# A change to a kernel

A Trainium2 kernel in raw Bass. Each change is traced through the code before it is run; then its result is given, and at the end why.

## The inputs

From the reference program:

~~~python
D_MODEL = 1024
BATCH = 1
SEQ = 1024
DEPTH = 2
CHUNK = 64
Q_BLOCK = 128
RMS_EPS = 1e-6
ROPE_BASE = 10000.0
RET_HEADS = 8
RET_QK_DIM = D_MODEL // RET_HEADS
RET_V_DIM = 2 * RET_QK_DIM
RET_QK_WIDTH = RET_HEADS * RET_QK_DIM
RET_WIDTH = RET_HEADS * RET_V_DIM
RET_IN = 2 * RET_QK_WIDTH + 2 * RET_WIDTH
MLA_HEADS = 8
MLA_NOPE = 128
MLA_ROPE = 64
MLA_V = 128
MLA_WIDTH = MLA_HEADS * MLA_V
Q_LORA = 384
KV_LORA = 256
MLA_IN = Q_LORA + MLA_WIDTH
DEPTH_2 = 1
N_MIXERS = 2
D_FF = 4 * D_MODEL
EPS = 1e-6
GLA_HEADS = 4
GLA_DK = D_MODEL // 2
GLA_DV = D_MODEL
GLA_HEAD_K = GLA_DK // GLA_HEADS
GLA_HEAD_V = GLA_DV // GLA_HEADS
GLA_GATE_RANK = 16
GLA_GATE_NORM = 16.0
GLA_CHUNK = 64
GLA_IN = 2 * GLA_DK + 2 * GLA_DV + GLA_GATE_RANK
FOX_HEADS = 16
FOX_HEAD_DIM = D_MODEL // FOX_HEADS
FOX_BLOCK = 128
FOX_IN = 3 * D_MODEL + FOX_HEADS + D_MODEL
_drawn_inputs = setup_inputs
def setup_inputs(seed=0):
    out = dict(first_inputs(seed))
    for name, value in second_inputs(seed + 1).items():
        if name != "x":
            out[name + "_2"] = value
    return out
def setup_inputs(seed=0):
    import zlib
    import numpy as np
    out = dict(_drawn_inputs(seed))
    spreads = {}
    factors = {'g_kv': 3.085,
     'g_kv_lat': 2.745,
     'g_pre_b': 2.803,
     'g_q_lat': 4.146,
     'g_post_b': 4.077,
     'l0_b_gk_2': 3.667,
     'l0_g_onorm_2': 9.0,
     'l0_norm_ffn_2': 3.868}
    for name, (base, spread) in spreads.items():
        noise = np.random.default_rng([zlib.crc32(name.encode()), seed]).standard_normal(out[name].shape)
        drawn = base * np.exp(spread * noise) if base else spread * noise
        out[name] = __import__('jax').numpy.asarray(drawn.astype(out[name].dtype))
    for name, factor in factors.items():
        out[name] = (out[name] * factor).astype(out[name].dtype)
    return out
~~~

## The kernel

This version passes the check below. Parts that the changes do not touch are left out, as marked.

~~~python
import math
import collections
import functools
import itertools
from contextlib import ExitStack
import concourse.bass as bass
import numpy as np
from concourse import mybir
F32 = mybir.dt.float32
F32R = mybir.dt.float32r
BF16 = mybir.dt.bfloat16
U32 = mybir.dt.uint32
# ... lines 13 to 16 left out
P = 128
SEQ = 1024
DM = 1024
NT = SEQ // P
KT = DM // P
HALF = 512
# ... lines 23 to 25 left out
RV = 2 * RQK
RET_CHUNK = 64
RET_W = RET_HEADS * RV
MLA_HEADS = 8
NOPE, MROPE, MV = 128, 64, 128
Q_LORA, KV_LORA = 384, 256
GLA_HEADS = 4
# ... lines 33 to 39 stand in the diff
    out = {}
    out["identity"] = np.eye(P, dtype=f)
    def rotary(width):
        half = width // 2
        inv = (f(10000.0) ** (-np.arange(half, dtype=f) / f(half))).astype(f)
        ang = np.arange(SEQ, dtype=f)[:, None] * inv[None, :]
        lay = lambda a: np.ascontiguousarray(a.astype(f).reshape(NT, P, half).transpose(1, 0, 2))
        return lay(np.cos(ang)), lay(np.sin(ang))
    out["cos_ret"], out["sin_ret"] = rotary(RQK)
    out["cos_mla"], out["sin_mla"] = rotary(MROPE)
    log_g = np.log(1.0 - np.exp2(-5.0 - np.arange(RET_HEADS, dtype=np.float64)))
    pos = np.arange(P)
    m, c = pos[:, None], pos[None, :]
    sees = (m // RET_CHUNK) <= (c // RET_CHUNK)
    dec = np.where(sees[None], np.exp(log_g[:, None, None] * (np.abs(m - c) - (c + 1))[None]), 0.0) * RQK ** -0.5
    out["ret_decay"] = np.ascontiguousarray(dec.transpose(1, 0, 2).astype(f))
    out["ret_xi"] = np.exp(log_g[None, :] * (pos[:, None] + 1)).astype(f)
    out["ret_zeta"] = (np.exp(log_g[None, :] * (P - 1 - pos[:, None])) * RQK ** -0.5).astype(f)
# ... lines 58 to 86 left out
    return np.ascontiguousarray(np.concatenate([uk, uq], axis=0).transpose(2, 1, 0, 3))
# ... lines 88 to 98 left out
    return np.ascontiguousarray(np.concatenate([row_tiles(w_uv).reshape(P, 4, HALF), rotary_columns(w_uq)], axis=1))
def retention_and_latents(nc, place, x, x_cols, gain_in, w_wide, w_narrow, gated, w, gain, g_post, x_next, g_kv, g_pre, w_lat, w_gate, g_lat,
# ... lines 101 to 105 left out
    KB = 1024
    with ExitStack() as ctx:
        def bank(name):
            return ctx.enter_context(nc.psum_tensor(name, [P, HALF], F32))
        sems = []
        def sem(name):
            sems.append(ctx.enter_context(nc.semaphore(name)))
# ... lines 113 to 143 left out
        oS = place("ra_oS", [P, 2, RV], F32, 195 * KB + 512)
# ... lines 145 to 154 left out
        def cols(t):
            src = staging if t < 2 else late_cols
# ... lines 157 to 167 left out
        KW = RET_W // P
# ... lines 169 to 177 left out
        gl = place("wa_gl", [P, 2, KW, P], F32R, 112 * KB)
# ... lines 179 to 202 left out
        with ExitStack() as first:
            def early_bank(name):
                return first.enter_context(nc.psum_tensor("ra_" + name, [P, HALF], F32))
            qkv_ps = [early_bank("qkv_ps0"), early_bank("qkv_ps1")]
            gate_ps, g_first, qkT_ps, s_ps, o_ps, k_ps = (
# ... lines 208 to 212 left out
        T_ps = [bank("la_T_ps0"), bank("la_T_ps1")]
# ... lines 214 to 255 left out
        block = ctx.enter_context(nc.Block())
# ... lines 257 to 271 left out
        def row_upper(act, kt):
            src, arrived, count = row_place(kt)
            act.wait_ge(arrived, count)
            act.activation(wh[kt][:, :], src, ACT.Copy, scale=gain[:, kt % n_gain:kt % n_gain + 1]).then_inc(wh_done, 1)
# ... lines 276 to 296 left out
        def _(sp):
# ... lines 298 to 319 left out
            def store(s, h, odd, t):
                sp.wait_ge(G_done, s + 1)
# ... lines 322 to 360 left out
            sp.dma_start(ident[:], con["identity"]).then_inc(ident_in, 16)
            for dst, name in ((rcos, "cos_ret"), (rsin, "sin_ret"), (xi, "ret_xi"), (zeta, "ret_zeta"), (carry, "ret_carry")):
                sp.dma_start(dst[:], con[name]).then_inc(con_in, 16)
            load_decay(0, 0)
            load_decay(1, 1)
            def load_row(kt):
                dst, arrived, _ = row_place(kt)
# ... lines 368 to 394 left out
            for t in range(NT):
# ... lines 396 to 399 left out
                if t in (4, 5):
                    dst = (gin, gin1)[t - 4]
# ... lines 402 to 421 left out
        def _(sp):
# ... lines 423 to 434 left out
            def load_row(kt):
                sp.wait_ge(wl_done, {9: 6, 10: 7, 11: 8, 12: 9, 13: 10, 14: 11, 15: 12}[kt])
                dst, arrived, _ = row_place(kt)
# ... lines 438 to 503 left out
        def _(act):
# ... lines 505 to 511 left out
            def first_upper(kt, half):
                act.wait_ge(first_in[half][kt // 2], 16)
                act.activation(wide[0][:, kt, half * HALF:(half + 1) * HALF], first_raw(kt, half), ACT.Copy,
                               scale=gain_in[:, kt:kt + 1]).then_inc(inh_done, 1)
# ... lines 516 to 623 left out
        def _(act):
# ... lines 625 to 631 left out
            def square_y(t, slot, stored):
# ... lines 633 to 635 left out
                act.activation(y[:, slot, :], y_ps[slot][:, :, :].rearrange("p a n -> p (a n)"), ACT.Square,
                               accum_out=sy[:, slot:slot + 1]).then_inc(sy_done, 1)
            def square_x(t):
# ... lines 639 to 645 left out
                act.activation(x_ps[:, :, :].rearrange("p a n -> p (a n)"), staging[:, t % 2, :], ACT.Square,
                               accum_out=ss[:, t:t + 1]).then_inc(ss_done, 1)
# ... lines 648 to 1278 left out
def attention(place, sems, banks, kv, cq, spare, gains, w_head, silu_gate, con, ident, staging, gated):
    kvh, kvl = kv
    cqh, cql = cq
    SCALE = (NOPE + MROPE) ** -0.5
    FAR = -1e30
    H = MLA_HEADS
    KB = 1024
# ... lines 1286 to 1319 left out
    s_ps, T_ps, j_ps, v_ps = banks
# ... lines 1321 to 1330 left out
    def groups(i):
# ... lines 1332 to 1389 left out
    def scalar(act, meanwhile):
# ... lines 1391 to 1405 left out
        def project_upper(h, u, g, first=False):
            act.wait_ge(j_mm, 4 * h + g + 1)
            dst, scale = ((qh, SCALE), (kh, 1.0))[g // 2]
            act.activation(dst[:, u, g % 2 * HALF:(g % 2 + 1) * HALF], project_bank(g, first)[:, :], ACT.Copy,
                           scale=scale).then_inc(jh_done, 1)
        def transposed_upper(h, i):
            for g, k0, nk in groups(i):
# ... lines 1413 to 1415 left out
                act.activation(pth[:, k0:k0 + nk, i % 2 * P:(i % 2 + 1) * P],
                               T_ps[g % 2][:, 0:nk * P].rearrange("p (k n) -> p k n", n=P), ACT.Copy).then_inc(Th_done, 1)
        def exponential(h, i, older):
# ... lines 1419 to 1422 left out
            act.activation(prob[:, i % 2, 0:w], s_ps[i % 2][:, :, :].rearrange("p a n -> p (a n)")[:, 0:w], ACT.Exp,
                           bias=nmax[:, i % 2:i % 2 + 1], accum_out=rsum[:, i % 2:i % 2 + 1]).then_inc(exp_done, 1)
# ... lines 1425 to 1448 left out
        def r_copy(t):
# ... lines 1450 to 1452 left out
            act.activation(qr[:, t % 2, :], (j_ps, v_ps)[t % 2][:, :], ACT.Copy, scale=SCALE).then_inc(qr_done, 1)
# ... lines 1454 to 1483 left out
        at = slice(*((2, 5), (0, 2))[part])
# ... lines 1485 to 1495 left out
        at = slice(half * HALF, (half + 1) * HALF)
        eng.wait_ge(rh_done, 2 * h + half + 1)
        eng.tensor_tensor(rl[:, at], twice[:, at], rh[:, at].bitcast(F32), ALU.subtract).then_inc(rl_done, 1)
    def gpsimd(pool):
# ... lines 1500 to 1503 left out
        pool.memset(late[0:1, :], FAR).then_inc(mask_done, 1)
# ... lines 1505 to 1541 left out
    def vector(dve, meanwhile):
        def project_lower(h, u, g, first=False):
            dve.wait_ge(jh_done, 4 * h + g + 1)
            at, bank = slice(g % 2 * HALF, (g % 2 + 1) * HALF), project_bank(g, first)
# ... lines 1546 to 1548 left out
            else:
                dve.tensor_tensor(kl[:, u, at], bank[:, :], kh[:, u, at].bitcast(F32), ALU.subtract).then_inc(jl_done, 1)
# ... lines 1551 to 1606 left out
    def tensor(pe, meanwhile):
# ... lines 1608 to 1612 left out
        def project(h, g, first=False):
# ... lines 1614 to 1621 left out
            for k in ks:
                src = k - 2 if g < 2 else k
# ... lines 1624 to 1692 left out
        for t in range(NT):
# ... lines 1694 to 1706 left out
            for k in range(4):
                last = pe.transpose(T_ps[t % 2][:, k * P:(k + 1) * P], rot[:, t % 2, k * P:(k + 1) * P], ident[:])
# ... lines 1709 to 1712 left out
        pe.wait_ge(mask_done, 1)
# ... lines 1714 to 1717 left out
        transposes(H - 1, NT - 1, 2)
        meanwhile(pe, 1)
        values(H - 1, 3, 1)
# ... lines 1721 to 1731 stand in the diff
    k, v = GLA_HEADS * GK, GLA_HEADS * GV
    qk = [w[:, :, i * k:(i + 1) * k].reshape(KT, P, GLA_HEADS, GK) for i in range(2)]
    vr = [w[:, :, 2 * k + i * v:2 * k + (i + 1) * v].reshape(KT, P, GLA_HEADS, GV) for i in range(2)]
# ... lines 1735 to 1747 stand in the diff
    qkh = place("gl_qkh", [P, KT, 2 * GK], F32R, 136 * KB)
    qkl = place("gl_qkl", [P, KT, 2 * GK], F32R, 180 * KB)
    vrh = place("gl_vrh", [P, KT, 2 * GV], F32R, 80 * KB)
    vrl = place("gl_vrl", [P, KT, 2 * GV], F32R, 96 * KB)
# ... lines 1752 to 1755 left out
    bias = place("gl_bias", [P, GLA_HEADS], F32, 79 * KB + 768)
    up_raw = place("gl_up_raw", [LOW, GK], F32, 79 * KB + 256)
    up_high = place("gl_up_high", [LOW, GK], F32R, 197 * KB)
    up = place("gl_up", [LOW, GK], F32R, 197 * KB + 512)
    parts = place("gl_parts", [LOW, 2], F32, 198 * KB)
    low_high = place("gl_low_high", [LOW, SEQ], F32R, 112 * KB)
# ... lines 1762 to 1768 stand in the diff
    k = place("gl_k", [P, SEQ], F32, 188 * KB)
# ... lines 1770 to 1782 stand in the diff
    j_ps, vr_ps, l_ps, T_ps, o_ps, k_ps = banks
    def sem(name):
        return sems("gl_" + name)
# ... lines 1786 to 1788 left out
    (ones_set, low_w_high, low_w_done, low_mm, low_high_done, low_done, up_high_done, up_done, wh_done, wl_done, z_mm, mn_done, d_done, e_done, ln_done, la_done, b_done, sub_done, exp_done,
     mul_done, qk_mm, qk_copied, vr_mm, silu_done, score_mm, part_done, mask_done, attend_mm, R_done,
     o_copied, sq_done, mo_done, ro_done, G_done) = (sem(n) for n in (
        "ones_set low_w_high low_w_done low_mm low_high_done low_done up_high_done up_done wh_done wl_done z_mm mn_done d_done e_done ln_done la_done b_done sub_done exp_done "
        "mul_done qk_mm qk_copied vr_mm silu_done score_mm part_done mask_done attend_mm R_done "
        "o_copied sq_done mo_done ro_done G_done").split())
    H = GLA_HEADS
    LAST = H * NT
    PIECES = 6
    def before(h, t, n):
        return (h, t - n) if t >= n else (h - 1, t - n + NT)
    def gates_of(h, half):
# ... lines 1801 to 1806 stand in the diff
        if i < 2:
            return qkh, qkl, range(4 * i, 4 * i + 4), 2 * GK
        return vrh, vrl, range(2 * (i - 2), 2 * (i - 2) + 2), 2 * GV
# ... lines 1810 to 1814 left out
    def sync(sp, meanwhile):
        def load_piece(h, i):
            sp.wait_ge(wl_done, PIECES * h + i - 1)
            _, _, rows, _ = piece_rows(i)
            src = w_qk if i < 2 else w_vr
            sp.dma_start(raw[:, i % 2, :], src[ds(h, 1), :, rows[0]:rows[-1] + 1, :].rearrange("a p k n -> p (a k n)"))\
# ... lines 1821 to 1824 left out
        def store(s, h, t):
            sp.wait_ge(G_done, s + 1)
            sp.dma_start(gated[t * P:(t + 1) * P, ds(h * GV, GV)], sr[:, t, :]).then_inc(g_out[t], 16)
# ... lines 1828 to 1847 left out
    def sync_early(sp, t):
        if t == 0:
            for dst, src in ((up_raw, w_up[:, 0:GK]), (bias, b_gk), (mask, masks), (parts, which)):
                sp.dma_start(dst[:], src).then_inc(con_in, 16)
# ... lines 1852 to 1882 left out
    def scalar(act, meanwhile):
# ... lines 1884 to 1889 left out
        def log_gates(h, half=None):
            at, count = gates_of(h, half)
            act.wait_ge(d_done, count)
            act.activation(mn[:, 1, at], mn[:, 1, at], ACT.Exp).then_inc(e_done, 1)
            act.wait_ge(e_done, count)
# ... lines 1895 to 1901 stand in the diff
                           ACT.Exp, scale=INV_NORM).then_inc(exp_done, 1)
        def qk_copy(h, g):
            act.wait_ge(qk_mm, 4 * h + g + 1)
            dst, scale = ((q, GK ** -0.5), (k, 1.0))[g % 2]
            act.activation(dst[:, g // 2 * HALF:(g // 2 + 1) * HALF], j_ps[:, g % 2, :], ACT.Copy,
                           scale=scale).then_inc(qk_copied, 1)
        def evacuate(s, h, t, older):
# ... lines 1909 to 1911 left out
            act.activation(v[:, t % 4, :], vr_ps[t % 2][:, 0:GV], ACT.Copy)
            if older:
                act.wait_ge(g_out[t], 16 * h)
            act.activation(sr[:, t, :], vr_ps[t % 2][:, GV:], ACT.Silu).then_inc(silu_done, 1)
        def output(s, t, older):
            act.wait_ge(attend_mm, s + 1)
            if older or t >= 2:
# ... lines 1919 to 1925 stand in the diff
                evacuate(s, h, t, older)
                if older or t >= 3:
                    _, tt = before(h, t, 3)
# ... lines 1929 to 1966 left out
    def gpsimd_early(pool):
# ... lines 1968 to 1970 left out
        pool.memset(ones[:], 1.0).then_inc(ones_set, 1)
    def gpsimd(pool):
        def rms_o(s, t):
            pool.wait_ge(sq_done, s + 1)
# ... lines 1975 to 2009 left out
    def vector(dve, meanwhile):
# ... lines 2011 to 2017 left out
        def split_gates(h, only=None):
# ... lines 2019 to 2028 left out
        def sum_gates(h, half=None):
# ... lines 2030 to 2033 left out
            for t in (range(NT) if half is None else range(BT * half, BT * half + BT)):
                at = slice(t * P, (t + 1) * P)
                last = dve.tensor_tensor_scan(b[:, at], ones[:, :], mn[:, 0, at], 0.0, ALU.mult, ALU.add)
            last.then_inc(b_done, 1)
        def exponents(h, c, older):
            dve.wait_ge(b_done, c + 1 if type(h) is int and h == 0 else h + 2)
# ... lines 2040 to 2068 stand in the diff
                dve.tensor_copy(R[:, :], k_ps[:, 0:GV]).then_inc(R_done, 1)
            else:
                dve.wait_ge(R_done, s)
                dve.scalar_tensor_tensor(R[:, :], R[:, :], last_decay[:, t:t + 1], k_ps[:, 0:GV],
                                         ALU.mult, ALU.add).then_inc(R_done, 1)
        def gate(s, t):
            dve.wait_ge(ro_done, s + 1)
            dve.wait_ge(silu_done, s + 1)
            dve.scalar_tensor_tensor(sr[:, t, :], oS[:, t % 2, :], ro[:, t % 2:t % 2 + 1], sr[:, t, :],
                                     ALU.mult, ALU.mult).then_inc(G_done, 1)
        def gather_weights(s, older):
            dve.wait_ge(score_mm, s + 1)
# ... lines 2081 to 2101 stand in the diff
                carry_state(s - 3, (t - 3) % NT, older)
            if older or t >= 4:
                gate(s - 4, (t - 4) % NT)
            if older or t >= 2:
# ... lines 2106 to 2157 left out
    def tensor(pe, meanwhile):
# ... lines 2159 to 2175 left out
        def gates(h, only=None):
# ... lines 2177 to 2190 left out
        def project_vr(s, h, t, older):
# ... lines 2192 to 2195 left out
            if older or t >= 2:
                pe.wait_ge(silu_done, s - 1)
            for r in range(KT):
                for i, (xx, w) in enumerate(((xl, vrh), (xh, vrl), (xh, vrh))):
                    last = pe.matmul(vr_ps[t % 2][:, :], xx[:, r, t * P:(t + 1) * P], w[:, r, :],
                                     start=(r == 0 and i == 0), stop=(r == KT - 1 and i == 2))
            last.then_inc(vr_mm, 1)
        def attend(s, t, older):
# ... lines 2204 to 2210 stand in the diff
                pe.matmul(o_ps[:, 0:GV], lv_rest[c][:, 0, at], R[:, :], start=False, stop=True)
            pe.matmul(k_ps[:, 0:GV], kt_[:, :], v[:, t % 4, :], start=True, stop=True).then_inc(attend_mm, 1)
        def scores(s, h, t, older):
            c, at = t // BT, slice(t % BT * P, (t % BT + 1) * P)
# ... lines 2215 to 2228 stand in the diff
                s = h * NT + t
                project_vr(s, h, t, older)
                if older or t >= 3:
# ... lines 2232 to 2240 left out
            if more:
                pe.wait_ge(mul_done, 2 * h + 2)
# ... lines 2243 to 2260 left out
        for s in range(LAST, LAST + 3):
            meanwhile(pe, s - LAST + NT)
            attend(s - 3, s % NT + NT - 3, 1)
# ... lines 2264 to 2270 stand in the diff
    KW = w.shape[0] // P
    xh, xl = xT
    y_ps, x_ps = banks
# ... lines 2274 to 2276 left out
    gh = [place(f"wb_gh{i}", [P, KW, P], F32R, row * KB) for i, row in enumerate((188, 64))]
    glo = [place(f"wb_gl{i}", [P, KW, P], F32R, row * KB) for i, row in enumerate((192, 68))]
    OWN = MLA_HEADS - 1
    gin = place("wb_gin", [P, OWN, P], F32, 72 * KB)
    first_gin = [place(f"wb_gin{t}", [P, OWN, P], F32, at_ * KB) for t, at_ in enumerate((16, 20))]
# ... lines 2282 to 2285 left out
    ss, ms, rms, sx, mx, rx = (place("wb_" + n, [P, 2], F32, SMALL + 32 * i)
                               for i, n in enumerate("ss ms rms sx mx rx".split()))
# ... lines 2288 to 2358 left out
        last = act.activation(gh[t % 2][:, 4 * half:n, :], g_place(t)[:, 4 * half:n, :], ACT.Copy)
# ... lines 2360 to 2363 left out
    def square_y(act, t):
        act.wait_ge(y_mm, t + 1)
        act.activation(xl[:, :, t * P:(t + 1) * P], y_ps[t % 2][:, :, :].rearrange("p a (k n) -> p (a k) n", n=P), ACT.Square,
                       accum_out=ss[:, t % 2:t % 2 + 1]).then_inc(ss_done, 1)
    def square_x(act, t):
        act.wait_ge(y_done, t + 1)
        act.activation(xl[:, :, t * P:(t + 1) * P], y[:, t % 2, :].rearrange("p (k n) -> p k n", k=KT), ACT.Square,
                       accum_out=sx[:, t % 2:t % 2 + 1]).then_inc(sx_done, 1)
# ... lines 2372 to 2418 left out
        last = dve.tensor_tensor(glo[t % 2][:, 4 * half:n, :], g_place(t)[:, 4 * half:n, :],
                                 gh[t % 2][:, 4 * half:n, :].bitcast(F32), ALU.subtract)
# ... lines 2421 to 2511 left out
def gla_closing(place, sems, banks, xT, w, gain, x, ident, neghalf, staging, arrived, x_next, gated, gl, wb):
    KB = 1024
    KW = w.shape[0] // P
    OWN = GV // P
    xh, xl = xT
    sr = gl.sr
    g_ps, y_ps, x_ps = banks
    WH_AT, WL_AT = [136, 180, 64, 132, 80, 84, 88, 92], [140, 184, 68, 188, 96, 100, 104, 108]
    wh = [place(f"wc_wh{kt}", [P, DM], F32R, WH_AT[kt] * KB) for kt in range(KW)]
# ... lines 2521 to 2527 stand in the diff
    SMALL = 198 * KB + 512 + 192
    sx, mx, rx = (place("wc_" + n, [P, 2], F32, SMALL + 32 * i) for i, n in enumerate(("sx", "mx", "rx")))
    def sem(name):
# ... lines 2531 to 2536 left out
    def load_row(sp, kt):
        if kt >= 2:
            sp.wait_ge(wl_done, kt - 1)
        else:
            sp.wait_ge(gl.wl_done, gl.pieces)
        sp.dma_start(staging[:, kt % 2, :], w[kt * P:(kt + 1) * P, :]).then_inc(raw_in[kt % 2], 16)
    def load_g(sp, t):
        if t == 0:
            sp.wait_ge(gl.z_mm, GLA_HEADS + 1)
        elif t == 1:
            sp.wait_ge(gl.exp_done, 2 * GLA_HEADS)
        else:
            sp.wait_ge(gT_mm, 2 * (t - 1))
        sp.wait_ge(gl.g_out[t], 16 * (GLA_HEADS - 1))
        sp.dma_start(gin[t % 2][:, :, :], gated[t * P:(t + 1) * P, :].rearrange("p (k n) -> p k n", n=P))\
          .then_inc(g_in[t % 2], 16)
    def load_res(sp, t):
        if t < 2:
            sp.wait_ge(gl.attend_mm, GLA_HEADS * NT)
# ... lines 2556 to 2586 left out
    def w_upper(act, kt):
        act.wait_ge(raw_in[kt % 2], 16 * (kt // 2 + 1))
        if kt == 0:
            act.wait_ge(gl.qk_mm, 4 * GLA_HEADS)
        if kt == 2:
# ... lines 2592 to 2597 stand in the diff
                       scale=gain[:, kt % OWN:kt % OWN + 1]).then_inc(wh_done, 1)
    def g_upper(act, t, half):
        act.wait_ge(gT_mm, 2 * t + half + 1)
        if half == 0:
            if t < 2:
                act.wait_ge(gl.attend_mm, (GLA_HEADS - 1) * NT + NT // 2)
# ... lines 2604 to 2607 left out
    def square_x(act, t):
        act.wait_ge(y_done, t + 1)
        act.activation(xl[:, :, t * P:(t + 1) * P], y[:, t % 2, :].rearrange("p (k n) -> p k n", k=KT), ACT.Square,
                       accum_out=sx[:, t % 2:t % 2 + 1]).then_inc(sx_done, 1)
# ... lines 2612 to 2704 left out
    def transpose_g(pe, t, half):
        if half == 0:
            pe.wait_ge(g_in[t % 2], 16 * (t // 2 + 1))
        else:
            pe.wait_ge(gl.G_done, (GLA_HEADS - 1) * NT + t + 1)
        if t == 0:
            pe.wait_ge(gl.qk_copied, 4 * GLA_HEADS)
        else:
            pe.wait_ge(gl_done, 2 * (t - 1) + half + 1)
        for k in range(4 * half, 4 * half + 4):
            mine = k - (KW - OWN)
            src = sr[:, t, mine * P:(mine + 1) * P] if mine >= 0 else gin[t % 2][:, k, :]
            last = pe.transpose(g_ps[half][:, k % 4 * P:(k % 4 + 1) * P], src, ident[:])
        last.then_inc(gT_mm, 1)
    def transpose_x(pe, t, half):
# ... lines 2720 to 2723 left out
        else:
            pe.wait_ge(gl.R_done, GLA_HEADS * NT)
# ... lines 2726 to 2728 left out
    def multiply(pe, t, kt):
        if kt == 0:
            if t == 0:
                pe.wait_ge(gl.silu_done, GLA_HEADS * NT)
            elif t == 1:
                pe.wait_ge(gl.mask_done, GLA_HEADS * NT)
# ... lines 2735 to 2767 left out
def feed_forward(place, sems, banks, x, xT, gain, w1, w2, g_final, neghalf, staging, arrived, out, gl, wc):
    KB = 1024
    NC = D_FF // HALF
    FT = HALF // P
# ... lines 2772 to 2783 stand in the diff
    raw = staging
    def sem(name):
        return sems("ff_" + name)
    raw_in = arrived
    (x_in, final_in, out_done, ss_done, ms_done, rms_done, wh_done,
     wl_done, f_mm, relu_done, sq_done, hh_done, hl_done, y_mm, y_added, fin_done) = (
        sem(n) for n in ("x_in final_in out_done ss_done ms_done rms_done "
                         "wh_done wl_done f_mm relu_done sq_done hh_done hl_done y_mm y_added fin_done").split())
    END = NC - 1
    def load_w(sp, c, n):
        if n < 4:
            src = w1[ds(c, 1), :, 2 * n:2 * n + 2, :].rearrange("a p k n -> p (a k n)")
        else:
            src = w2[ds(c * HALF + (n - 4) * P, P), :]
        sp.dma_start(raw[:, n % 2, :], src).then_inc(raw_in[n % 2], 16)
# ... lines 2799 to 2807 left out
    def sync(sp):
# ... lines 2809 to 2814 left out
        for t in range(NT):
            sp.dma_start(acc[t][:, :], x[t * P:(t + 1) * P, :]).then_inc(x_in, 16)
# ... lines 2817 to 2822 left out
        for t in range(NT - 1):
            sp.wait_ge(fin_done, t + 1)
            sp.dma_start(out[t * P:(t + 1) * P, :], acc[t][:, :]).then_inc(out_done, 16)
        for half in range(2):
            at = slice(half * HALF, (half + 1) * HALF)
            sp.wait_ge(fin_done, NT + half)
            sp.dma_start(out[(NT - 1) * P:NT * P, at], acc[NT - 1][:, at]).then_inc(out_done, 16)
        sp.wait_ge(out_done, 16 * (NT + 1))
    def w_upper(act, c, n):
        act.wait_ge(raw_in[n % 2], 64 * c + 16 * (n // 2) + 16)
        if n < 4:
            for k in range(2):
                kt = 2 * n + k
                last = act.activation(w1h[n][:, k, :], raw[:, n % 2, k * HALF:(k + 1) * HALF], ACT.Copy,
                                      scale=gain[:, kt:kt + 1])
# ... lines 2838 to 2840 left out
    def scalar_later(act, t):
        if t == 1:
            act.wait_ge(gl.G_done, GLA_HEADS * NT)
# ... lines 2844 to 2850 left out
    def scalar(act):
        def groups(c, first):
            for j in range(8):
# ... lines 2854 to 2860 left out
                act.wait_ge(sq_done, 8 * c + j + 1)
# ... lines 2862 to 2870 left out
        for t in range(NT - 1):
            act.wait_ge(y_added, NT * END + t + 1)
            act.activation(xl[:, :, t * P:(t + 1) * P], acc[t][:, :].rearrange("p (k n) -> p k n", k=KT), ACT.Square,
                           accum_out=ss[:, t:t + 1]).then_inc(ss_done, 1)
        for half in range(2):
            act.wait_ge(y_added, NT * END + NT + half)
            act.activation(xl[:, 4 * half:4 * half + 4, (NT - 1) * P:NT * P],
                           acc[NT - 1][:, half * HALF:(half + 1) * HALF].rearrange("p (k n) -> p k n", k=4), ACT.Square,
                           accum_out=ss[:, NT - 1 + half:NT + half]).then_inc(ss_done, 1)
# ... lines 2880 to 2908 left out
    def vector(dve):
        def groups(c, first):
            for j in range(8):
                dve.wait_ge(relu_done, 8 * c + j + 1)
                dve.scalar_tensor_tensor(f_ps[j % 2][:, :], f_ps[j % 2][:, :], 0.0, relu[:, :], ALU.max,
                                         ALU.mult).then_inc(sq_done, 1)
# ... lines 2915 to 2944 left out
        halves = [slice(half * HALF, (half + 1) * HALF) for half in range(2)]
        for half, at in enumerate(halves):
# ... lines 2947 to 2952 left out
        for at in halves:
# ... lines 2954 to 3013 left out
def build(nc, t, out):
# ... lines 3015 to 3024 left out
    with ExitStack() as whole:
        ident = whole.enter_context(nc.sbuf_tensor("ident", [P, P], F32))
        neghalf = whole.enter_context(nc.sbuf_tensor("neghalf", [P, 1], F32))
        gains = whole.enter_context(nc.sbuf_tensor("gains", [P, t["gains"].shape[1]], F32))
        staging = whole.enter_context(nc.sbuf_tensor("staging", [P, 2, DM], F32))
        arrived = {stage: [whole.enter_context(nc.semaphore(f"{stage}_arrived{i}")) for i in range(2)]
# ... lines 3031 to 3034 left out
        def place(name, shape, dt, offset):
            return nc.alloc_sbuf_tensor_at(name, shape, dt, offset=floor + offset)
        KB = 1024
# ... lines 3038 to 3040 left out
        with ExitStack() as opening:
            first = [opening.enter_context(nc.semaphore(n)) for n in (
# ... lines 3043 to 3053 left out
        with ExitStack() as first:
            def bank(name, shape=(P, HALF)):
                return first.enter_context(nc.psum_tensor(name, list(shape), F32))
            heads_banks = (bank("gl_j_ps", (P, 2, HALF)), [bank("gl_vr_ps0"), bank("gl_vr_ps1")], bank("gl_l_ps"),
                           bank("gl_T_ps"), bank("gl_o_ps"), bank("gl_k_ps"))
        with ExitStack() as zeroth:
            def bank(name, shape=(P, HALF)):
                return zeroth.enter_context(nc.psum_tensor(name, list(shape), F32))
            y_ps = bank("wb_y_ps0", (P, 2, HALF)), (bank("wb_spare", (P, 2, HALF)), bank("wb_y_ps1", (P, 2, HALF)))[1]
            opening_banks = (y_ps, [bank("wb_x_ps0"), bank("wb_x_ps1")])
        with ExitStack() as fourth:
            def bank(name, shape=(P, HALF)):
                return fourth.enter_context(nc.psum_tensor(name, list(shape), F32))
            attention_banks = ([bank(f"at_s_ps{i}", (P, 2, HALF)) for i in range(2)], [bank("at_T_ps0"), bank("at_T_ps1")],
                               bank("at_j_ps"), bank("at_v_ps"))
        with ExitStack() as second:
            def bank(name, shape=(P, HALF)):
                return second.enter_context(nc.psum_tensor(name, list(shape), F32))
# ... lines 3072 to 3074 left out
        def sems(name):
            return whole.enter_context(nc.semaphore(name))
        attended, attend = attention(place, sems, attention_banks, kv, cq, spare, gain("g_latents"), t["w_heads_b"], silu_gate,
                                     con, ident, staging, gated_b)
        wb = attention_closing(place, sems, opening_banks, xT, t["w_out_b"], x1, t["g_post_b"], ident, neghalf, staging,
                               arrived["close_b"], x2, gated_b, attended)
        gl, heads, early = gla_heads(place, sems, heads_banks, xT, gain("g_mix"), t["w_qk_c"], t["w_vr_c"], t["w_low_c"],
                                     t["w_gk_up"], t["b_gk"], con["gla_masks"], con["gla_parts"], ident, neghalf, staging,
                                     arrived["gla"], gated_c, wb)
        wc = gla_closing(place, sems, (g_ps, y_ps, x_ps), xT, t["w_out_c"], gain("g_onorm"), x2, ident, neghalf, staging,
                         arrived["close_c"], x3, gated_c, gl, wb)
        later, last = feed_forward(place, sems, (g_ps, y_ps), x3, xT, gain("g_ffn"), t["w_ff1"], t["w_ff2"], t["g_final"],
                                   neghalf, staging, arrived["ffn"], out, gl, wc)
        block = whole.enter_context(nc.Block())
# ... lines 3089 to 3124 left out
def lay_out(i):
# ... lines 3126 to 3130 left out
    arrays = {
# ... lines 3132 to 3139 left out
        "w_gk_up": np.tile(i["l0_w_gk_up_2"], (6, 1)), "b_gk": columns(i["l0_b_gk_2"]),
# ... lines 3141 to 3159 left out
~~~

## The check

Each version is built for the chip and then run in the instruction-level simulator with its race detector on. The run must end, and the outputs must be finite and agree with the reference within bounds. A version can fail by a data race, a semaphore race, a deadlock, NaN or inf, wrong values, a read of memory that it has not written, or a refusal by the build. The simulator fills memory that was never written with NaN and refuses most reads of bytes that still belong to an earlier tile.

## Change 1, to the kernel above

~~~diff
--- before.py
+++ after.py
@@ -33,7 +33,8 @@
 GK = 128
 GV = 256
 GRANK = 16
-GLA_LEVELS = 7
+GLA_BLOCKS = (1, 4, 16)
+GLA_HALF = 64
 D_FF = 4 * DM
 def shape_constants():
     f = np.float32
@@ -1721,11 +1722,15 @@
     return (Attended(sg[:, (H - 1) % 2, :], j_mm, s_mm, exp_done, v_mm, g_done, g_out, qrT_mm),
             (sync, scalar, gpsimd, vector, tensor))
 def gla_masks():
-    out = np.zeros((P, GLA_LEVELS, P // 2), np.uint32)
-    for level in range(GLA_LEVELS):
-        size = 1 << level
-        for block in range(P // (2 * size)):
-            out[2 * block * size:(2 * block + 1) * size, level, block * size:(block + 1) * size] = 1
+    out = np.zeros((P, P), np.uint32)
+    token = np.arange(P)[:, None]
+    at = 0
+    for n in GLA_BLOCKS:
+        groups = P // (4 * n)
+        for r in range(3):
+            out[:, at:at + groups] = token // n == 4 * np.arange(groups)[None, :] + r
+            at += groups
+    out[:GLA_HALF, at] = 1
     return out
 def gla_columns(w_in):
     w = w_in.reshape(KT, P, -1)
@@ -1735,13 +1740,18 @@
     lay = lambda parts: np.ascontiguousarray(np.concatenate(parts, axis=3).transpose(2, 1, 0, 3))
     return lay(qk), lay(vr), np.ascontiguousarray(np.tile(w[:, :, 2 * k + 2 * v:], (1, 1, 6)).transpose(1, 0, 2))
 Heads = collections.namedtuple("Heads", "sr pieces wl_done z_mm exp_done g_out attend_mm qk_mm b_done mul_done vr_mm qk_copied "
-                                        "silu_done mask_done R_done G_done")
+                                        "silu_done mask_done R_done G_done score_mm")
 Opening = collections.namedtuple("Opening", "meanwhile programs split wl_done y_mm y_done xl_done x_out attended")
 Closing = collections.namedtuple("Closing", "meanwhile programs split wl_done gT_mm gl_done y_mm y_done xl_done xn_done x_out")
 def gla_heads(place, sems, banks, xT, gain, w_qk, w_vr, w_low, w_up, b_gk, masks, which, ident, neghalf, staging, arrived, gated, wb):
     KB = 1024
-    NL = GLA_LEVELS
-    KD = NL
+    NL = len(GLA_BLOCKS)
+    BY_REF = (0, 96, 160)
+    QUERIES = 192
+    PARTS = 3 * NL + 2
+    LEVEL_AT = (P, P + QUERIES, 0)
+    HALVES_AT, KEYS_AT = QUERIES, QUERIES + GLA_HALF
+    MASK_AT = [3 * sum(P // (4 * m) for m in GLA_BLOCKS[:i]) for i in range(NL + 1)]
     BT = NT // 2
     INV_NORM = 1.0 / 16.0
     xh, xl = xT
@@ -1762,7 +1772,10 @@
     low = place("gl_low", [LOW, SEQ], F32R, 144 * KB)
     mn = place("gl_mn", [P, 2, SEQ], F32, 64 * KB)
     b = place("gl_b", [P, SEQ], F32, 128 * KB)
-    lv_main = [place(f"gl_lv{c}", [P, NL + 1, HALF], F32, at * KB) for c, at in enumerate((148, 112))]
+    EXPONENTS = NL * BT * QUERIES + (NL - 1) * HALF + HALF
+    lv_main = [place(f"gl_lv{c}", [P, EXPONENTS], F32, at * KB) for c, at in enumerate((148, 112))]
+    own_qk = [[place(f"gl_own_{n}{i}", [P, 2, P], F32, at) for i, at in enumerate(ats)]
+              for n, ats in (("q", (194 * KB, 148 * KB + 4 * EXPONENTS)), ("k", (77 * KB, 112 * KB + 4 * EXPONENTS)))]
     lv_rest = [place(f"gl_lv_rest{c}", [P, 2, HALF], F32, at * KB) for c, at in enumerate((164, 168))]
     last_decay = place("gl_last_decay", [P, NT], F32, 79 * KB + 800)
     q = place("gl_q", [P, SEQ], F32, 132 * KB)
@@ -1770,13 +1783,12 @@
     v = place("gl_v", [P, 4, GV], F32, 72 * KB)
     sr = place("gl_sr", [P, NT, GV], F32, 172 * KB)
     oS = place("gl_oS", [P, 2, GV], F32, 192 * KB)
-    osq = place("gl_osq", [P, GV], F32, 194 * KB)
     aT = place("gl_aT", [P, P], F32, 195 * KB)
     aT_parts = [place("gl_aT_even", [P, P], F32, 78 * KB + 256), place("gl_aT_odd", [P, P], F32, 78 * KB + 768)]
     kt_ = place("gl_kt_", [P, P], F32, 195 * KB + 512)
     R = place("gl_R", [P, GV], F32, 196 * KB)
     ones = place("gl_ones", [P, P], F32, 76 * KB)
-    mask = place("gl_mask", [P, NL, P // 2], U32, 76 * KB + 512)
+    mask = place("gl_mask", [P, P], U32, 76 * KB + 512)
     so = place("gl_so", [P, 8], F32, 79 * KB + 832)
     mo = place("gl_mo", [P, 2], F32, 79 * KB + 864)
     ro = place("gl_ro", [P, 2], F32, 79 * KB + 896)
@@ -1801,6 +1813,24 @@
         if half is None:
             return slice(0, SEQ), h + 2
         return slice(half * HALF, (half + 1) * HALF), half + 1
+    def queries(c, level):
+        at = level * BT * QUERIES
+        return lv_main[c][:, at:at + BT * QUERIES].rearrange("p (t n) -> p t n", t=BT)
+    def keys(c, level):
+        at = NL * BT * QUERIES + (level - 1) * HALF
+        return lv_main[c][:, at:at + HALF]
+    def halves(c):
+        return lv_main[c][:, EXPONENTS - HALF:EXPONENTS]
+    def own_chunk(src, t):
+        if t >= NT - 4:
+            return own_qk[src is k][t // 2 - 2][:, t % 2, :]
+        return src[:, t * P:(t + 1) * P]
+    def by_reference(c, level, r):
+        n = GLA_BLOCKS[level]
+        return queries(c, level)[:, :, BY_REF[r]:BY_REF[r] + 32 * (3 - r)].rearrange("p t (g x) -> p t g x", x=(3 - r) * n)
+    def behind_reference(src, level, r):
+        n = GLA_BLOCKS[level]
+        return src.rearrange("p (t g x) -> p t g x", t=BT, x=4 * n)[:, :, :, (r + 1) * n:]
     def gate_bank(half, first):
         return vr_ps[half][:, :] if first else j_ps[:, half, :]
     def piece_rows(i):
@@ -1895,7 +1925,8 @@
             act.activation(mn[:, 1, at], mn[:, 1, at], ACT.Ln, bias=1.0).then_inc(ln_done, 1)
         def exponentials(h, c):
             act.wait_ge(sub_done, 2 * h + c + 1)
-            act.activation(lv_main[c][:, :, :], lv_main[c][:, :, :], ACT.Exp, scale=INV_NORM)
+            act.activation(lv_main[c][:, :], lv_main[c][:, :], ACT.Exp, scale=INV_NORM)
+            act.activation(lv_rest[c][:, 1, :], lv_rest[c][:, 1, :], ACT.Exp, scale=INV_NORM)
             act.activation(lv_rest[c][:, 0, :], b[:, c * HALF:(c + 1) * HALF], ACT.Exp, scale=INV_NORM)
             act.activation(last_decay[:, BT * c:BT * (c + 1)],
                            b[:, c * HALF:(c + 1) * HALF].rearrange("p (t n) -> p t n", n=P)[:, :, P - 1],
@@ -1919,7 +1950,7 @@
                 act.wait_ge(G_done, s - 1)
             act.activation(oS[:, t % 2, :], o_ps[:, 0:GV], ACT.Copy).then_inc(o_copied, 1)
             act.wait_ge(o_copied, s + 1)
-            act.activation(osq[:, :], oS[:, t % 2, :], ACT.Square, accum_out=so[:, t % 2:t % 2 + 1]).then_inc(sq_done, 1)
+            act.activation(o_ps[:, 0:GV], oS[:, t % 2, :], ACT.Square, accum_out=so[:, t % 2:t % 2 + 1]).then_inc(sq_done, 1)
         def head(h, older, more):
             for t in range(NT):
                 s = h * NT + t
@@ -2040,29 +2071,46 @@
             if older:
                 dve.wait_ge(attend_mm, (h - 1) * NT + BT * c + BT)
             at = slice(c * HALF, (c + 1) * HALF)
-            for level in range(NL):
-                n = 1 << level
-                src = b[:, at].rearrange("p (g u n) -> p g u n", u=2, n=n)
-                dst = lv_main[c][:, level, :].rearrange("p (g u n) -> p g u n", u=2, n=n)
-                mid = src[:, :, 0, n - 1:n].broadcast_to([P, HALF // (2 * n), n])
-                dve.tensor_tensor(dst[:, :, 0, :], mid, src[:, :, 0, :], ALU.subtract)
-                dve.tensor_tensor(dst[:, :, 1, :], src[:, :, 1, :], mid, ALU.subtract)
+            for level, n in enumerate(GLA_BLOCKS):
+                if level:
+                    src = b[:, at].rearrange("p (g n) -> p g n", n=n)
+                    dve.tensor_tensor(keys(c, level).rearrange("p (g n) -> p g n", n=n),
+                                      src[:, :, n - 1:n].broadcast_to([P, HALF // n, n]), src, ALU.subtract)
+                for r in range(3):
+                    src = b[:, at].rearrange("p (t g x) -> p t g x", t=BT, x=4 * n)
+                    dve.tensor_tensor(by_reference(c, level, r), behind_reference(b[:, at], level, r),
+                                      src[:, :, :, (r + 1) * n - 1:(r + 1) * n].broadcast_to([P, BT, 32 // n, (3 - r) * n]),
+                                      ALU.subtract)
+            n = GLA_HALF
+            src = b[:, at].rearrange("p (t u n) -> p t u n", u=2, n=n)
+            dst = halves(c).rearrange("p (t u n) -> p t u n", u=2, n=n)
+            mid = src[:, :, 0, n - 1:n].broadcast_to([P, BT, n])
+            dve.tensor_tensor(dst[:, :, 0, :], mid, src[:, :, 0, :], ALU.subtract)
+            dve.tensor_tensor(dst[:, :, 1, :], src[:, :, 1, :], mid, ALU.subtract)
             src = b[:, at].rearrange("p (t n) -> p t n", n=P)
-            dve.tensor_tensor(lv_main[c][:, KD, :].rearrange("p (t n) -> p t n", n=P),
+            dve.tensor_tensor(lv_rest[c][:, 1, :].rearrange("p (t n) -> p t n", n=P),
                               src[:, :, P - 1:P].broadcast_to([P, BT, P]), src, ALU.subtract).then_inc(sub_done, 1)
         def products(h, c):
             dve.wait_ge(exp_done, 2 * h + c + 1)
             dve.wait_ge(qk_copied, 4 * h + 2 * c + 2)
             at = slice(c * HALF, (c + 1) * HALF)
             for level in range(NL):
-                n = 1 << level
-                dst = lv_main[c][:, level, :].rearrange("p (g u n) -> p g u n", u=2, n=n)
-                for u, src in enumerate((k, q)):
-                    dve.tensor_tensor(dst[:, :, u, :], dst[:, :, u, :],
-                                      src[:, at].rearrange("p (g u n) -> p g u n", u=2, n=n)[:, :, u, :], ALU.mult)
-            dve.tensor_tensor(lv_main[c][:, KD, :], lv_main[c][:, KD, :], k[:, at], ALU.mult)
-            dve.tensor_tensor(lv_rest[c][:, 0, :], lv_rest[c][:, 0, :], q[:, at], ALU.mult)
-            dve.tensor_tensor(lv_rest[c][:, 1, :], q[:, at], k[:, at], ALU.mult).then_inc(mul_done, 1)
+                if level:
+                    dve.tensor_tensor(keys(c, level), keys(c, level), k[:, at], ALU.mult)
+                for r in range(3):
+                    dst = by_reference(c, level, r)
+                    dve.tensor_tensor(dst, dst, behind_reference(q[:, at], level, r), ALU.mult)
+            dst = halves(c).rearrange("p (t u n) -> p t u n", u=2, n=GLA_HALF)
+            for u, src in enumerate((k, q)):
+                dve.tensor_tensor(dst[:, :, u, :], dst[:, :, u, :],
+                                  src[:, at].rearrange("p (t u n) -> p t u n", u=2, n=GLA_HALF)[:, :, u, :], ALU.mult)
+            if c:
+                for src in (q, k):
+                    for i in range(2):
+                        dve.tensor_copy(own_qk[src is k][i][:, :, :],
+                                        src[:, HALF + 2 * i * P:HALF + 2 * (i + 1) * P].rearrange("p (t n) -> p t n", n=P))
+            dve.tensor_tensor(lv_rest[c][:, 1, :], lv_rest[c][:, 1, :], k[:, at], ALU.mult)
+            dve.tensor_tensor(lv_rest[c][:, 0, :], lv_rest[c][:, 0, :], q[:, at], ALU.mult).then_inc(mul_done, 1)
         def carry_state(s, t, older):
             dve.wait_ge(attend_mm, s + 1)
             if t == 0:
@@ -2081,21 +2129,23 @@
             if older:
                 dve.wait_ge(attend_mm, s)
                 wait_alone(dve)
-            dve.tensor_copy(kt_[:, :], T_ps[:, P:2 * P])
-            for i, level in enumerate((0, None, 2, 1, 4, 3, 6, 5)):
-                dst, n = aT_parts[i % 2], 1 << (level or 0)
-                if i >= 2:
-                    dve.wait_ge(part_done, (NL + 1) * s + i - 1)
+            dve.tensor_copy(kt_[:, :], T_ps[:, KEYS_AT:KEYS_AT + P])
+            dve.copy_predicated(aT_parts[0][:, :], ident[:].bitcast(U32), l_ps[:, 0:P]).then_inc(part_done, 1)
+            dve.copy_predicated(aT_parts[1][:, GLA_HALF:], mask[:, MASK_AT[-1]:MASK_AT[-1] + 1].broadcast_to([P, GLA_HALF]),
+                                T_ps[:, HALVES_AT:HALVES_AT + GLA_HALF]).then_inc(part_done, 1)
+            i = 2
+            for level, n in enumerate(GLA_BLOCKS):
+                bank, groups = (l_ps, l_ps, T_ps)[level], P // (4 * n)
+                for r in range(3):
+                    dve.wait_ge(part_done, PARTS * s + i - 1)
                     wait_alone(dve)
-                if level is None:
-                    last = dve.copy_predicated(dst[:, :], ident[:].bitcast(U32), T_ps[:, 0:P])
-                else:
-                    last = dve.copy_predicated(
-                        dst[:, :].rearrange("p (g u n) -> p g u n", u=2, n=n)[:, :, 1, :],
-                        mask[:, level, :].rearrange("p (g n) -> p g n", n=n),
-                        l_ps[:, level * (P // 2):(level + 1) * (P // 2)].rearrange("p (g n) -> p g n", n=n))
-                last.then_inc(part_done, 1)
-            dve.wait_ge(part_done, (NL + 1) * s + NL + 1)
+                    at, x, w = LEVEL_AT[level] + BY_REF[r], (3 - r) * n, MASK_AT[level] + r * groups
+                    dve.copy_predicated(
+                        aT_parts[i % 2][:, :].rearrange("p (g x) -> p g x", x=4 * n)[:, :, (r + 1) * n:],
+                        mask[:, w:w + groups].unsqueeze(2).broadcast_to([P, groups, x]),
+                        bank[:, at:at + groups * x].rearrange("p (g x) -> p g x", x=x)).then_inc(part_done, 1)
+                    i += 1
+            dve.wait_ge(part_done, PARTS * s + PARTS)
             dve.tensor_tensor(aT[:, :], aT_parts[0][:, :], aT_parts[1][:, :], ALU.add).then_inc(mask_done, 1)
         def step(s, h, t, older):
             if older or t >= 3:
@@ -2204,7 +2254,7 @@
             c, at = t // BT, slice(t % BT * P, (t % BT + 1) * P)
             pe.wait_ge(mask_done, s + 1)
             if older:
-                pe.wait_ge(o_copied, s)
+                pe.wait_ge(sq_done, s)
                 pe.wait_ge(R_done, s)
             pe.matmul(o_ps[:, 0:GV], aT[:, :], v[:, t % 4, :], start=True, stop=(t == 0))
             if t:
@@ -2215,14 +2265,14 @@
             pe.wait_ge(mul_done, 2 * h + c + 1)
             if older:
                 pe.wait_ge(mask_done, s)
-            pe.matmul(T_ps[:, 0:P], ones[:, :], lv_rest[c][:, 1, at], start=True, stop=True)
-            pe.transpose(T_ps[:, P:2 * P], lv_main[c][:, KD, at], ident[:])
+            qc, kc = own_chunk(q, t), own_chunk(k, t)
+            pe.transpose(T_ps[:, KEYS_AT:KEYS_AT + P], lv_rest[c][:, 1, at], ident[:])
+            pe.matmul(l_ps[:, 0:P], kc, qc, start=True, stop=True)
             for level in range(NL):
-                n = 1 << level
-                last = pe.matmul(l_ps[:, level * (P // 2):(level + 1) * (P // 2)].rearrange("p (g n) -> p g n", n=n),
-                                 lv_main[c][:, level, at],
-                                 lv_main[c][:, level, at].rearrange("p (g u n) -> p g u n", u=2, n=n)[:, :, 1, :],
-                                 start=True, stop=True)
+                pe.matmul((l_ps, l_ps, T_ps)[level][:, LEVEL_AT[level]:LEVEL_AT[level] + QUERIES],
+                          keys(c, level)[:, at] if level else kc, queries(c, level)[:, t % BT, :], start=True, stop=True)
+            last = pe.matmul(T_ps[:, HALVES_AT:HALVES_AT + GLA_HALF], halves(c)[:, at],
+                             halves(c)[:, t % BT * P + GLA_HALF:(t % BT + 1) * P], start=True, stop=True)
             last.then_inc(score_mm, 1)
         def head(h, older, more):
             for t in range(NT):
@@ -2264,7 +2314,7 @@
             if s < LAST + 2:
                 scores(s - 2, H - 1, s % NT + NT - 2, 1)
     return (Heads(sr, PIECES * H, wl_done, z_mm, exp_done, g_out, attend_mm, qk_mm, b_done, mul_done, vr_mm, qk_copied,
-                  silu_done, mask_done, R_done, G_done),
+                  silu_done, mask_done, R_done, G_done, score_mm),
             (sync, scalar, gpsimd, vector, tensor), (sync_early, scalar_early, gpsimd_early, vector_early))
 def attention_closing(place, sems, banks, xT, w, x, g_post, ident, neghalf, staging, arrived, x_next, gated, at):
     KB = 1024
@@ -2521,7 +2571,7 @@
     wl = [place(f"wc_wl{kt}", [P, DM], F32R, WL_AT[kt] * KB) for kt in range(KW)]
     gin = [place(f"wc_gin{i}", [P, KW - OWN, P], F32, at * KB) for i, at in enumerate((144, 128))]
     gh = [place(f"wc_gh{i}", [P, KW, P], F32R, at * KB) for i, at in enumerate((148, 156))]
-    glo = [place(f"wc_gl{i}", [P, KW, P], F32R, at * KB) for i, at in enumerate((152, 160))]
+    glo = [place(f"wc_gl{i}", [P, KW, P], F32R, at * KB) for i, at in enumerate((152, 164))]
     xin = place("wc_xin", [P, 2, DM], F32, 112 * KB)
     y = place("wc_y", [P, 2, DM], F32, 120 * KB)
     xn = place("wc_xn", [P, DM], F32, 168 * KB)
@@ -2592,6 +2642,7 @@
             act.wait_ge(gl.b_done, GLA_HEADS + 1)
         if kt == 3:
             act.wait_ge(gl.mul_done, 2 * GLA_HEADS)
+            act.wait_ge(gl.score_mm, GLA_HEADS * NT - 4)
         if kt == 4:
             act.wait_ge(gl.vr_mm, GLA_HEADS * NT)
         act.activation(wh[kt][:, :], staging[:, kt % 2, :], ACT.Copy,
@@ -2772,12 +2823,12 @@
     xh, xl = xT
     f_ps, y_ps = banks
     w1h = [place(f"ff_w1h{n}", [P, 2, HALF], F32R, at * KB) for n, at in enumerate((72, 76, 128, 148))]
-    w1l = [place(f"ff_w1l{n}", [P, 2, HALF], F32R, at * KB) for n, at in enumerate((164, 192, 144, 152))]
+    w1l = [place(f"ff_w1l{n}", [P, 2, HALF], F32R, at * KB) for n, at in enumerate((160, 192, 144, 152))]
     hh = place("ff_hh", [P, FT, SEQ], F32R, 80 * KB)
     hl = place("ff_hl", [P, FT, SEQ], F32R, 96 * KB)
     w2h = [place(f"ff_w2h{f}", [P, DM], F32R, at * KB) for f, at in enumerate((136, 180, 64, 132))]
     w2l = [place(f"ff_w2l{f}", [P, DM], F32R, at * KB) for f, at in enumerate((140, 184, 68, 188))]
-    acc = [place(f"ff_acc{t}", [P, DM], F32, at * KB) for t, at in enumerate((156, 160, 112, 116, 120, 124, 172, 176))]
+    acc = [place(f"ff_acc{t}", [P, DM], F32, at * KB) for t, at in enumerate((156, 164, 112, 116, 120, 124, 172, 176))]
     relu = place("ff_relu", [P, HALF], F32, 196 * KB)
     SMALL = 198 * KB
     ss, ms, rms = (place("ff_" + n, [P, NT + 1], F32, SMALL + 64 * i) for i, n in enumerate(("ss", "ms", "rms")))
~~~

### Trace

1. Hunks, in order.
- Constants: `GLA_BLOCKS = (1, 4, 16)` and `GLA_HALF` replace seven levels.
- `gla_masks`: now [128, 128].
- `Heads`: gains `score_mm`.
- Layout constants, then `lv_main` flat, `own_qk` new, `osq` gone, `mask` smaller, and new view helpers.
- `exponentials`: extra Exp on `lv_rest[c][:, 1, :]`. Square now writes `o_ps`.
- `exponents`, `products`, `gather_weights`, `scores`: rewritten. `attend` waits on `sq_done`.
- `wc_gl1` moves 160→164 KB. `w_upper` kt 3 gains a `score_mm` wait. `ff_w1l0` moves 164→160, `ff_acc1` 160→164.

2. Sizes. `EXPONENTS` = 3·4·192 + 2·512 + 512 = 3840 floats = 15360 bytes. `lv_main[0]` covers 148–163 KB and own_q1 163–164. `lv_rest[0]` begins at 164. `lv_main[1]` covers 112–127, own_k1 127–128, and `b` begins at 128. own_q0 is 194–195, between `oS` (192–194) and `aT` (195). `mask` is 512 bytes, 76.5–77 KB; own_k0 is 77–78; `aT_even` begins at 78.25. No overlap among tiles live together.

3. Is every word of `lv_main` written before the whole-tile Exp? Per tile, r=0,1,2 fill 96+64+32 = 192 columns at 0, 96, 160. Three levels end at 2304. `keys` for levels 1 and 2 occupy 2304–3328, and `halves` 3328–3840. All 3840 are written, so no NaN enters. `lv_rest[c][:, 1, :]` is written before `sub_done`, which precedes its Exp.

4. Shapes. For n=1, r=0, `by_reference` is [P,4,32,3], `behind_reference` is [P,4,32,3], and the broadcast is [P,4,32,3]. For n=4, r=1 they are [P,4,8,8]. For n=16, r=2 they are [P,4,2,16]. There are three free dims at most, and the Trainium skill's scalar-operand page describes `tensor_tensor` as three 3-D patterns, partitions apart. The t step of 192 in the destination needs its own dim, which is available.

5. PSUM columns. `l_ps` holds 0–128 own, 128–320 level 0, 320–512 level 1: exactly 512 fp32. `T_ps` holds 0–192 level 2, 192–256 halves, 256–384 keys. Each matmul is a lone start/stop, so clearing bits elsewhere in the bank loses no partial sum. Writes follow `mask_done >= s`; DVE reads follow `score_mm >= s+1`.

6. Mask columns. 3·32 = 96, +3·8 = 120, +3·2 = 126, then column 126 for the half: 127 of 128. `MASK_AT` is [0, 96, 120, 126]. For level 1, r=2: w = 96+16 = 112, and the builder's `at` there is also 112. Agreement holds.

7. Is each key/query pair covered once, and correctly? n=1 covers different tokens within 4, n=4 different blocks within 16, n=16 within 64, and the half covers keys 0–63 with queries 64–127. The diagonal comes from `ident` over k·q. Query factor exp(b_q − b_ref) times key factor exp(b_ref − b_key) gives the right decay. At n=1 the key is its own reference, so raw `kc` is right. All exponents point the same way as before, so nothing grows. Each element is always written into the same part, leaving the other part's element at its initial value, as earlier. The initial clear is left out.

8. `PARTS` = 3·3+2 = 11. Increments are i=0, i=1, then nine. i=2 waits for 11s+1, i=10 for 11s+9, and the final wait is 11s+11. Each wait covers the last write of the same part, and the count matches.

9. Can `q`/`k` change while PE still reads them for tiles 0–3? The next head's `qk_copy` waits `qk_mm >= 4h+g+1`. The printed `if more:` block stands after the tile loop, and with the lag of two, scores for t=5 are already issued by its end. The tensor-engine page states that matmuls start and complete in program order. Tiles 6 and 7 would read afterwards, but `own_chunk` sends t≥4 to the copies.

10. Can the copies be overwritten early? `products(h, 1)` follows `exponents(h, 1)` on DVE, which waits `attend_mm >= 8(h−1)+8`, all tiles of the former head. Their first readers wait `mul_done >= 2h+2`, incremented after the copies on the same engine. Both sides are ordered.

11. `lv_rest[c][:, 1, :]` is now first written in `exponents` rather than `products`. For a later head the `attend_mm` wait covers the PE transpose. In head 0 it is an earlier write at 166–168 and 170–172 KB. ACT already wrote the neighbouring half shortly after `sub_done`, but that is a different engine and instant. The earlier tenants' lines are left out, so this stays a small doubt.

12. Square into `o_ps`: fp32, legal for ScalarE. It follows `o_copied >= s+1`. `attend(s)` now waits `sq_done >= s`, so it cannot overwrite or collide with Square of s−1. Closing reuses that bank: the first-half wait in `transpose_x` is left out, but `Heads` carries no `o_copied`. Of its fields only `G_done` follows an output copy, and it comes after `ro_done`, hence after `sq_done`.

13. Closing memory. `g_upper` for t<2 waits `attend_mm >= 28`, meaning tiles 0–3 of the last head. gh0, gl0 and gh1 fill 148–160, inside `lv_main[0]`, which is finished. gl1 at its old 160–164 would hit own_q1, still read for tiles 6 and 7; at 164–168 it meets `lv_rest[0]`, finished. `xin` waits for all 32 attends. `y` follows PE work issued later.

14. `wh[3]` at 132 overwrites `q`: the new wait is 32−4 = 28, which is score of s=27, the last direct reader. `wl[3]` at 188 over `k` follows `wh_done`.

15. Could that wait deadlock ACT? Scores of 27 are issued at PE step 29, which needs `silu_done >= 28` and attend 26, hence output 25, done in ACT step 28 (t=4). So kt 3 must sit after t=4 on ACT. kt 4 waits `vr_mm >= 32`, a still later PE point. The placement of kt 3 is left out, so a hang is possible but not shown.

16. Feed-forward. `w1l0` at 160 meets own_q1. It is computed after `w1h0`, which lands on `v` (72–76) and so must follow all attends; the `G_done >= 32` wait at t == 1 is printed. `acc1` takes gl1's address as before, so its earlier wait still fits. `w1h1` over own_k0 is covered likewise.

17. Names. `own_qk[src is k]` indexes the q list or the k list by a bool, matching the list order. `k` is assigned before any call. Any leftover use of `osq` or `KD` in left-out lines is not visible.

18. Weighing. No printed line yields a fault. The riskiest new access is PE's direct read of `q`/`k` for tiles 0–3, closed by PE order before `qk_mm` and by `score_mm >= 28` for kt 3. Remaining doubts are the placement of kt 3's wait and the earlier `lv_rest` write. The forecast is a pass.

Verdict before the run: it passes the check (chance of passing: 80 in 100).

### Result

The version passed the check. It also gave the right result on a Trainium2 chip.

## Why change 1 passed

A near version failed with a data race:

~~~text
RaceCondition: Single-core race (core 0)
WRITE(ff_w1l0_9856) without proper synchronization with prior op WRITE(wc_gl1_9845) which is DVE instruction #2238, but this WRITE is only synchronized with DVE instructions through #2236.
Prior Instruction I-14902 : DVE TensorTensor wait:S[wc_gh_done]>=7 out=[dt.float32r@wc_gl1_9845_set:[[1024, 128], [1, 512]]] in=[dt.float32@wc_g_ps0_set:[[512, 128], [1, 512]], dt.float32@wc_gh1_9843_set:[[1024, 128], [1, 512]]] op=AluOpType.subtract  update:S[wc_gl_done]++1
[cut]
~~~

From that version to this one:

~~~diff
--- before.py
+++ after.py
@@ -2824,10 +2824,10 @@
     f_ps, y_ps = banks
     w1h = [place(f"ff_w1h{n}", [P, 2, HALF], F32R, at * KB) for n, at in enumerate((72, 76, 128, 148))]
-    w1l = [place(f"ff_w1l{n}", [P, 2, HALF], F32R, at * KB) for n, at in enumerate((164, 192, 144, 152))]
+    w1l = [place(f"ff_w1l{n}", [P, 2, HALF], F32R, at * KB) for n, at in enumerate((160, 192, 144, 152))]
     hh = place("ff_hh", [P, FT, SEQ], F32R, 80 * KB)
     hl = place("ff_hl", [P, FT, SEQ], F32R, 96 * KB)
     w2h = [place(f"ff_w2h{f}", [P, DM], F32R, at * KB) for f, at in enumerate((136, 180, 64, 132))]
     w2l = [place(f"ff_w2l{f}", [P, DM], F32R, at * KB) for f, at in enumerate((140, 184, 68, 188))]
-    acc = [place(f"ff_acc{t}", [P, DM], F32, at * KB) for t, at in enumerate((156, 160, 112, 116, 120, 124, 172, 176))]
+    acc = [place(f"ff_acc{t}", [P, DM], F32, at * KB) for t, at in enumerate((156, 164, 112, 116, 120, 124, 172, 176))]
     relu = place("ff_relu", [P, HALF], F32, 196 * KB)
     SMALL = 198 * KB
~~~

The easiest place to break is the reuse of 160–168 KB. `own_qk` puts own_q1 at `148 * KB + 4 * EXPONENTS`, which is 163–164 KB. PE still reads it for tiles 6 and 7 of the last head, so `wc_gl1` moved from 160 to 164 KB.

Feed-forward must follow that move. `ff_w1l0` is its first low weight tile, and the near version left it at 164 KB, on top of `wc_gl1`. Its message names that pair: the write of `ff_w1l0` is ordered only through DVE #2236, while #2238 still writes `wc_gl1`. That write waits for `wc_gh_done` >= 7, likely t = 3, half 0.

The line `enumerate((160, 192, 144, 152))` puts `ff_w1l0` at 160–164 KB. No printed closing buffer lies there once `wc_gl1` has gone, leaving only finished gla tiles beneath it. `ff_acc1` takes 164 KB, so it again shares its address with `wc_gl1`, as 160 KB was shared in the passing kernel. There `ff_w1l0` at 164 KB was clear of `wc_gl1` at 160 KB.

The rule comes from the message: two DVE writes to the same bytes need a synchronised order. The waits ahead of the `ff_w1l0` write and the `ff_acc1` load are left out.

The trace in hindsight. The forecast was right. Steps 13 and 16 decided it, but step 16 checked `ff_w1l0` only against own_q1. It never said that 164 KB would have met `wc_gl1`, the pair that raced in the near version.

Step 12 is false in "Of its fields only `G_done` follows an output copy". `g_out` follows it as well, since `store` waits for `G_done`, and `attend_mm` and `R_done` follow the copies of earlier tiles through the `sq_done` wait.

Steps 7, 11, 12, 15 and 16 leaned on left-out lines. The pass settles, for the simulator, the doubts over the early `lv_rest` write, the `o_ps` reuse and the placement of the kt 3 wait. The chip run shows a right result, not the absence of every race.

To carry over. When a buffer moves to a new address, list every later-stage tile at both the old and the new address, and check that the first one written at the new address waits for the moved buffer's last access, and the first at the old address for the last access of whatever now lies there.
